# Row softmax with temperature 0.5 over a 16×1024×512 fp32 tensor

A Trainium2 kernel in Tile, and a series of changes to it. Each change is traced through the code, then its result is given.

The kernel flattens the input to 16384 rows of 512 and cuts them into 8 chunks of 128 partitions by 16 rows, held in six SBUF tiles; chunks 6 and 7 reuse the tiles of chunks 0 and 1. The chunks form 11 blocks: three for chunk 0, one each for chunks 1 to 6, two for chunk 7. For each block VectorE takes the negated row maximum and doubles it, ScalarE computes exp(2x - 2max) in place with the row sum in `accum_out`, and VectorE takes the reciprocal and scales the rows, with ScalarE taking the last `b // 8` rows of a block of `b`. Loads go out on the sync queue and stores on the scalar queue. The code writes no semaphores; the waits come from the recorded reads and writes of each tile, in the order in which the code writes them.

## The reference

~~~python
import numpy as np
def setup_inputs():
    batch, seq, dim = 16, 1024, 512
    return {
        "x": np.random.randn(batch, seq, dim).astype(np.float32),
    }
def reference(x: np.ndarray) -> np.ndarray:
    temp = 0.5
    x_scaled = x / temp
    x_max = np.max(x_scaled, axis=-1, keepdims=True)
    exp_x = np.exp(x_scaled - x_max)
    return (exp_x / np.sum(exp_x, axis=-1, keepdims=True)).astype(np.float32)
import numpy as _np_drawn
_drawn = setup_inputs
def setup_inputs():
    _np_drawn.random.seed(32153532)
    return _drawn()
~~~

## The kernel

This version passes the check below.

~~~python
from contextlib import ExitStack
import concourse.bass as bass
import concourse.tile as tile
from concourse import bass_utils, mybir
from concourse._compat import with_exitstack
@with_exitstack
def kernel_body(
    ctx: ExitStack,
    tc: tile.TileContext,
    x: bass.AP,
    out: bass.AP,
):
    nc = tc.nc
    fp32 = mybir.dt.float32
    P = nc.NUM_PARTITIONS
    AX = mybir.AxisListType.X
    EXP = mybir.ActivationFunctionType.Exp
    COPY = mybir.ActivationFunctionType.Copy
    MAX = mybir.AluOpType.max
    D = x.shape[-1]
    xf = x.flatten_outer_dims()
    of = out.flatten_outer_dims()
    N = xf.shape[0]
    G = 16
    C = N // (P * G)
    assert C * P * G == N
    xr = xf.rearrange("(c p g) d -> c p g d", p=P, g=G)
    outr = of.rearrange("(c p g) d -> c p g d", p=P, g=G)
    WHOLE = [(0, G)]
    LOADS = [[(0, 4), (4, G)]] + [WHOLE] * 7
    BLOCKS = [[(0, 4), (4, 8), (8, G)]] + [WHOLE] * 6 + [[(0, 8), (8, G)]]
    STORES = [[(0, 8), (8, G)]] + [WHOLE] * 7
    BMAX = 16
    BUFS = 6
    data = ctx.enter_context(tc.tile_pool(name="data", bufs=BUFS))
    stats = ctx.enter_context(tc.tile_pool(name="stats", bufs=6))
    ctx.enter_context(tc.manual_schedule())
    warm = stats.tile([P, 1], fp32, name="warm", bufs=1)
    nc.vector.memset(warm, 0.0)
    nc.scalar.activation(out=warm, in_=warm, func=EXP)
    chunks = {}
    blocks = [(c, lo, hi) for c in range(C) for lo, hi in BLOCKS[c]]
    n = len(blocks)
    biases, sums, recips = {}, {}, {}
    def load(c):
        if c < BUFS:
            chunks[c] = data.tile([P, G, D], fp32, name="xt")
        else:
            chunks[c] = chunks[c - BUFS]
        xt = chunks[c]
        for lo, hi in LOADS[c]:
            nc.sync.dma_start(out=xt[:, lo:hi, :], in_=xr[c][:, lo:hi, :])
    def shift(i):
        c, lo, hi = blocks[i]
        if c not in chunks:
            load(c)
        b = hi - lo
        negmax = stats.tile([P, BMAX], fp32, name="negmax")
        nc.vector.tensor_reduce(
            negmax[:, 0:b], chunks[c][:, lo:hi, :], axis=AX, op=MAX, negate=True
        )
        biases[i] = stats.tile([P, BMAX], fp32, name="bias")
        nc.vector.tensor_scalar_mul(biases[i][:, 0:b], negmax[:, 0:b], 2.0)
    def exponentials(i):
        c, lo, hi = blocks[i]
        sums[i] = stats.tile([P, BMAX], fp32, name="sums")
        for g in range(hi - lo):
            row = chunks[c][:, lo + g, :]
            nc.scalar.activation(
                out=row,
                in_=row,
                func=EXP,
                bias=biases[i][:, g : g + 1],
                scale=2.0,
                accum_out=sums[i][:, g : g + 1],
            )
    def scale_vector(i):
        c, lo, hi = blocks[i]
        b = hi - lo
        k = b - b // 8
        recips[i] = stats.tile([P, BMAX], fp32, name="recip")
        nc.vector.reciprocal(recips[i][:, 0:b], sums[i][:, 0:b])
        rows = chunks[c][:, lo : lo + k, :]
        nc.vector.tensor_mul(
            rows, rows, recips[i][:, 0:k].unsqueeze(2).broadcast_to((P, k, D))
        )
    def scale_scalar(i):
        c, lo, hi = blocks[i]
        b = hi - lo
        for g in range(b - b // 8, b):
            row = chunks[c][:, lo + g, :]
            nc.scalar.activation(
                out=row, in_=row, func=COPY, scale=recips[i][:, g : g + 1]
            )
    def store(i):
        c, _, end = blocks[i]
        if end < G:
            return
        for lo, hi in STORES[c]:
            nc.scalar.dma_start(
                out=outr[c][:, lo:hi, :], in_=chunks[c][:, lo:hi, :]
            )
    shift(0)
    shift(1)
    exponentials(0)
    for i in range(n):
        if i + 1 < n:
            exponentials(i + 1)
        scale_vector(i)
        scale_scalar(i)
        if i + 2 < n:
            shift(i + 2)
        store(i)
_INS = ['x']
_OUTS = [((16, 1024, 512), 'float32')]
def kernel(**inputs):
    import numpy as _np
    import concourse.bacc as _bacc
    import concourse.tile as _tile
    from concourse import mybir as _mybir
    from concourse.bass_utils import run_bass_kernel_spmd as _run
    nc = _bacc.Bacc("TRN2", target_bir_lowering=False, num_devices=1)
    arrays, args = {}, []
    for name in _INS:
        a = _np.ascontiguousarray(inputs[name])
        if a.dtype.kind in "iu":
            a = a.astype(_np.int64)
        arrays[f"in_{name}_dram"] = a
        args.append(nc.dram_tensor(f"in_{name}_dram", a.shape, _mybir.dt.from_np(a.dtype), kind="ExternalInput").ap())
    for i, (shape, dtype) in enumerate(_OUTS):
        dt = _mybir.dt.from_np(_np.dtype(dtype))
        args.append(nc.dram_tensor(f"out_{i}_dram", shape, dt, kind="ExternalOutput").ap())
    with _tile.TileContext(nc) as tc:
        kernel_body(tc, *args)
    r = _run(nc, [arrays], core_ids=[0])
    got = tuple(r.results[0][f"out_{i}_dram"] for i in range(len(_OUTS)))
    return got[0]
~~~

## The check

Each version is built for the chip and then run in the instruction-level simulator with its race detector on. The run must end, and the outputs must be finite and agree with the reference within bounds. A version can fail by a data race (a PSUM bank conflict among them), a semaphore race, a deadlock, NaN or inf, wrong values, a read of memory that it has not written, or a refusal by the build. The simulator fills memory that was never written with NaN and refuses most reads of bytes that still belong to an earlier tile. Tile gives a tile its slot at its first write; tiles of one tag take their slots in the order in which the code first writes them, while other ready work may be reordered; a deadlock over slots is found when the kernel is built.

## Change 1, to the kernel above

~~~diff
--- before.py
+++ after.py
@@ -27,9 +27,9 @@
     xr = xf.rearrange("(c p g) d -> c p g d", p=P, g=G)
     outr = of.rearrange("(c p g) d -> c p g d", p=P, g=G)
     WHOLE = [(0, G)]
-    LOADS = [[(0, 4), (4, G)]] + [WHOLE] * 7
+    LOADS = [[(0, 4), (4, G)]] + [WHOLE] * 6 + [[(0, G - 1)]]
     BLOCKS = [[(0, 4), (4, 8), (8, G)]] + [WHOLE] * 6 + [[(0, 8), (8, G)]]
-    STORES = [[(0, 8), (8, G)]] + [WHOLE] * 7
+    STORES = [WHOLE] * 8
     BMAX = 16
     BUFS = 6
     data = ctx.enter_context(tc.tile_pool(name="data", bufs=BUFS))
@@ -61,10 +61,22 @@
         )
         biases[i] = stats.tile([P, BMAX], fp32, name="bias")
         nc.vector.tensor_scalar_mul(biases[i][:, 0:b], negmax[:, 0:b], 2.0)
-    def exponentials(i):
+    def load_last_row(signal):
+        seen = stats.tile([P, 1], fp32, name="seen", bufs=1)
+        nc.gpsimd.tensor_copy(out=seen, in_=signal)
+        c = C - 1
+        halves = "p (h d) -> p h d"
+        to = chunks[c - BUFS][:, G - 1, :].rearrange(halves, h=2)
+        of_ = xr[c][:, G - 1, :].rearrange(halves, h=2)
+        for p0, p1 in ((P - 2, P), (0, P - 2)):
+            nc.gpsimd.dma_start(
+                out=to[p0:p1], in_=of_[p0:p1], max_dma_last_dim=2 * D
+            )
+    def exponentials(i, rows):
         c, lo, hi = blocks[i]
-        sums[i] = stats.tile([P, BMAX], fp32, name="sums")
-        for g in range(hi - lo):
+        if i not in sums:
+            sums[i] = stats.tile([P, BMAX], fp32, name="sums")
+        for g in rows:
             row = chunks[c][:, lo + g, :]
             nc.scalar.activation(
                 out=row,
@@ -74,6 +86,8 @@
                 scale=2.0,
                 accum_out=sums[i][:, g : g + 1],
             )
+            if c == BUFS - 1 and g == 10:
+                load_last_row(sums[i][:, g : g + 1])
     def scale_vector(i):
         c, lo, hi = blocks[i]
         b = hi - lo
@@ -94,23 +108,28 @@
             )
     def store(i):
         c, _, end = blocks[i]
-        if end < G:
-            return
         for lo, hi in STORES[c]:
-            nc.scalar.dma_start(
-                out=outr[c][:, lo:hi, :], in_=chunks[c][:, lo:hi, :]
-            )
+            if hi == end:
+                nc.scalar.dma_start(
+                    out=outr[c][:, lo:hi, :], in_=chunks[c][:, lo:hi, :]
+                )
     shift(0)
     shift(1)
-    exponentials(0)
+    def rows(i):
+        c, lo, hi = blocks[i]
+        cut = hi - lo - (2 if c == 1 else 0)
+        return range(cut), range(cut, hi - lo)
+    exponentials(0, rows(0)[0])
     for i in range(n):
         if i + 1 < n:
-            exponentials(i + 1)
+            exponentials(i + 1, rows(i + 1)[0])
         scale_vector(i)
         scale_scalar(i)
         if i + 2 < n:
             shift(i + 2)
         store(i)
+        if i + 1 < n:
+            exponentials(i + 1, rows(i + 1)[1])
 _INS = ['x']
 _OUTS = [((16, 1024, 512), 'float32')]
 def kernel(**inputs):
~~~

This change gives the last row of the last chunk to `load_last_row`, called in chunk 5's exponentials, makes every store whole, and runs chunk 1's last two exponentials after the preceding block's store. Two things are to be checked: whether the gpsimd write into row `G - 1` of `chunks[1]` is ordered after that chunk's store, and whether `scale_vector` finds every column of `sums[i]` written.

`load_last_row` runs when `c == BUFS - 1 and g == 10`, which is block 7 (chunk 5), written in trip `i = 6`. Chunk 1 is block 3, and `store(3)` is written in trip 3. Both touch row 15 of one tile, so the write after the read is recorded and the gpsimd DMAs wait for the store's completion semaphore, which the Trainium skill's page "DMA: Bandwidth & Descriptors" names as the ordering available between DMAs. The two pieces cover partitions 126–127 and 0–125. `load(7)` in trip 7 writes rows 0 to 14 only, and `shift(10)` in trip 8 reads row 15 after its writer.

`rows(3)` gives `range(0, 14)` and `range(14, 16)`. Trip 2 runs the first before `scale_vector(2)` and the second after `store(2)`, and `if i not in sums` keeps one tile for both. In trip 3 `reciprocal` reads `sums[3][:, 0:16]` and finds 14 + 2 = 16 written columns. For every other block `rows` gives the full range first and an empty one second.

With whole stores, `hi == end` holds only at `end` 16, once per chunk, after its last block is scaled.

Verdict: it passes the check.

Result: the version passed the check.

## Change 2, to the kernel above

~~~diff
--- before.py
+++ after.py
@@ -27,9 +27,9 @@
     xr = xf.rearrange("(c p g) d -> c p g d", p=P, g=G)
     outr = of.rearrange("(c p g) d -> c p g d", p=P, g=G)
     WHOLE = [(0, G)]
-    LOADS = [[(0, 4), (4, G)]] + [WHOLE] * 7
+    LOADS = [[(0, 4), (4, G)]] + [WHOLE] * 6 + [[(0, G - 1)]]
     BLOCKS = [[(0, 4), (4, 8), (8, G)]] + [WHOLE] * 6 + [[(0, 8), (8, G)]]
-    STORES = [[(0, 8), (8, G)]] + [WHOLE] * 7
+    STORES = [WHOLE] * 8
     BMAX = 16
     BUFS = 6
     data = ctx.enter_context(tc.tile_pool(name="data", bufs=BUFS))
~~~

This change loads only the first `G - 1` rows of the last chunk and stores chunk 0 in one piece. Two things are to be checked: whether `STORES` still sends every row of chunk 0 to `outr[0]` after its scaling, and whether every row of `chunks[7]` that `shift` and `exponentials` read holds data from `xr[7]`.

`store` still returns while `end < G`, so chunk 0 reaches its DMA only in `store(2)`, in trip 2. By then trips 0, 1 and 2 have scaled rows 0–3, 4–7 and 8–15. `STORES[0]` is now one piece `(0, 16)`, and all 16 rows leave after their scaling.

`LOADS` has 1 + 6 + 1 entries, and the last is `[(0, G - 1)]`. `load(7)`, in trip 7, sets `chunks[7]` to `chunks[1]` and writes rows 0 to 14. No other line loads row 15 for chunk 7. The last writer of that row before `shift(10)` is `scale_scalar(3)` in trip 3, which left the finished softmax of row 15 of `xr[1]`. The bytes are written and belong to the same tile, so the read is accepted.

In trip 8 `shift(10)` reduces rows 8–15, and block 10 then takes a softmax of those probabilities. Each lies in [0, 1], so each exponential of the doubled value lies between 1 and 7.4, and no output exceeds 7.4/512, about 0.0145. The 128 output rows with `g` = 15 of chunk 7 come out nearly flat and unrelated to their own rows of `x`.

Verdict: it gives wrong values.

Result: the version gave wrong values.

~~~text
output 0 (16, 1024, 512): relative error 8.100e-02 (under 2e-2 is asked for); farthest at (14, 447, 148): 0.001946639153175056 for 0.5482419729232788
~~~

## Change 3, on top of change 1

~~~diff
--- before.py
+++ after.py
@@ -24,41 +24,60 @@
     G = 16
     C = N // (P * G)
     assert C * P * G == N
-    xr = xf.rearrange("(c p g) d -> c p g d", p=P, g=G)
-    outr = of.rearrange("(c p g) d -> c p g d", p=P, g=G)
-    WHOLE = [(0, G)]
-    LOADS = [[(0, 4), (4, G)]] + [WHOLE] * 6 + [[(0, G - 1)]]
-    BLOCKS = [[(0, 4), (4, 8), (8, G)]] + [WHOLE] * 6 + [[(0, 8), (8, G)]]
-    STORES = [WHOLE] * 8
+    GROUPS = [(0,), (1,), (2, 3, 4), (5,), (6,), (7,)]
+    LOADS = [
+        [(0, 4), (4, G)],
+        [(0, G)],
+        [(0, 22), (22, 48)],
+        [(0, G)],
+        [(0, G)],
+        [(0, G - 1)],
+    ]
+    BLOCKS = [[(0, 4), (4, 8), (8, G)]] + [[(0, G)]] * 6 + [[(0, 8), (8, G)]]
     BMAX = 16
     BUFS = 6
-    data = ctx.enter_context(tc.tile_pool(name="data", bufs=BUFS))
+    data = ctx.enter_context(tc.tile_pool(name="data", bufs=1))
     stats = ctx.enter_context(tc.tile_pool(name="stats", bufs=6))
     ctx.enter_context(tc.manual_schedule())
     warm = stats.tile([P, 1], fp32, name="warm", bufs=1)
     nc.vector.memset(warm, 0.0)
     nc.scalar.activation(out=warm, in_=warm, func=EXP)
-    chunks = {}
+    chunks, group_of, waiting = {}, {}, {}
+    for k, members in enumerate(GROUPS):
+        first, m = members[0], len(members)
+        hbm = slice(first * P * G, (first + m) * P * G)
+        into = xf[hbm].rearrange("(p g) d -> p g d", p=P)
+        back = of[hbm].rearrange("(p g) d -> p g d", p=P)
+        if first < BUFS:
+            xt = data.tile([P, m * G, D], fp32, name=f"xt{k}")
+        else:
+            xt = group_of[first - BUFS][0]
+        for at, c in enumerate(members):
+            group_of[c] = (xt, into, back, k, at * G)
+            chunks[c] = xt[:, at * G : (at + 1) * G, :]
+        waiting[k] = list(LOADS[k])
     blocks = [(c, lo, hi) for c in range(C) for lo, hi in BLOCKS[c]]
     n = len(blocks)
     biases, sums, recips = {}, {}, {}
     def load(c):
-        if c < BUFS:
-            chunks[c] = data.tile([P, G, D], fp32, name="xt")
-        else:
-            chunks[c] = chunks[c - BUFS]
-        xt = chunks[c]
-        for lo, hi in LOADS[c]:
-            nc.sync.dma_start(out=xt[:, lo:hi, :], in_=xr[c][:, lo:hi, :])
+        xt, into, _, k, at = group_of[c]
+        while waiting[k] and waiting[k][0][0] < at + G:
+            lo, hi = waiting[k].pop(0)
+            nc.sync.dma_start(out=xt[:, lo:hi, :], in_=into[:, lo:hi, :])
     def shift(i):
         c, lo, hi = blocks[i]
-        if c not in chunks:
-            load(c)
+        load(c)
         b = hi - lo
         negmax = stats.tile([P, BMAX], fp32, name="negmax")
-        nc.vector.tensor_reduce(
-            negmax[:, 0:b], chunks[c][:, lo:hi, :], axis=AX, op=MAX, negate=True
-        )
+        cuts = [lo, 6, hi] if c == 3 else [lo, hi]
+        for a, z in zip(cuts, cuts[1:]):
+            nc.vector.tensor_reduce(
+                negmax[:, a - lo : z - lo],
+                chunks[c][:, a:z, :],
+                axis=AX,
+                op=MAX,
+                negate=True,
+            )
         biases[i] = stats.tile([P, BMAX], fp32, name="bias")
         nc.vector.tensor_scalar_mul(biases[i][:, 0:b], negmax[:, 0:b], 2.0)
     def load_last_row(signal):
@@ -66,11 +85,11 @@
         nc.gpsimd.tensor_copy(out=seen, in_=signal)
         c = C - 1
         halves = "p (h d) -> p h d"
-        to = chunks[c - BUFS][:, G - 1, :].rearrange(halves, h=2)
-        of_ = xr[c][:, G - 1, :].rearrange(halves, h=2)
+        to = chunks[c][:, G - 1, :].rearrange(halves, h=2)
+        row = group_of[c][1][:, G - 1, :].rearrange(halves, h=2)
         for p0, p1 in ((P - 2, P), (0, P - 2)):
             nc.gpsimd.dma_start(
-                out=to[p0:p1], in_=of_[p0:p1], max_dma_last_dim=2 * D
+                out=to[p0:p1], in_=row[p0:p1], max_dma_last_dim=2 * D
             )
     def exponentials(i, rows):
         c, lo, hi = blocks[i]
@@ -108,11 +127,9 @@
             )
     def store(i):
         c, _, end = blocks[i]
-        for lo, hi in STORES[c]:
-            if hi == end:
-                nc.scalar.dma_start(
-                    out=outr[c][:, lo:hi, :], in_=chunks[c][:, lo:hi, :]
-                )
+        _, _, back, _, at = group_of[c]
+        if end == G:
+            nc.scalar.dma_start(out=back[:, at : at + G, :], in_=chunks[c])
     shift(0)
     shift(1)
     def rows(i):
~~~

This change gives chunks 2, 3 and 4 one tile with its own row layout, loaded in two pieces, creates all tiles up front with `bufs=1`, and splits chunk 3's reduction at row 6. Two things are to be checked: whether `load` issues each piece in `waiting[k]` before a `shift` reads its rows, and whether `into` and `back` map each tile row to the same HBM row.

Chunks 2, 3 and 4 start at tile rows 0, 16 and 32 of a 48-row tile. `load(2)` issues `(0, 22)` because 0 < 16, and keeps `(22, 48)` because 22 is not below 16. `load(3)` issues it, as 22 < 32, and `load(4)` finds the list empty. Each `shift` calls `load` before its reduction, so rows 0–15, 16–31 and 32–47 are all covered. Chunk 3's cuts `[0, 6, 16]` fill `negmax` columns 0–5 and 6–15.

`into` and `back` use one slice `hbm` and one pattern, so tile row (p, j) is HBM row `first * P * G + p * m * G + j` for both, with `m * G` = 48 for chunks 2 to 4. `store` sends rows `at` to `at + G` when `end == G`, once per chunk.

The tiles `xt0` to `xt3` have separate names, one slot each, and take 32 + 32 + 96 + 32 = 192 KiB per partition, below the roughly 208 KiB usable by the Trainium skill's page "SBUF — State Buffer". Chunk 7 reuses `xt1`: `store(3)` is in trip 3, the gpsimd write of row 15 in trip 6, and `load(7)` of rows 0–14 in trip 7.

Verdict: it passes the check.

Result: the version passed the check.
